# A change to a kernel

A Trainium2 kernel in raw Bass. Each change is traced through the code before it is run; then its result is given, and at the end why.

## The inputs

From the reference program:

~~~python
D_MODEL = 1024
BATCH = 1
SEQ = 512
DEPTH = 4
CHUNK = 64
N_META = 16
N_MIXERS = 3
N_POOL_LAYERS = (DEPTH + 2) // 3
N_DIFF_LAYERS = (DEPTH + 1) // 3
N_CONV_LAYERS = DEPTH // 3
POOL_WINDOWS = (2, 4, 8, 16)
POOL_GROUP = D_MODEL // len(POOL_WINDOWS)
DA_HEADS = 8
DA_HEAD_DIM = D_MODEL // (2 * DA_HEADS)
Q_BLOCK = 128
REL_BUCKETS = 32
REL_MAX_DIST = 128
CONV_WIDTH = 31
FFN_HIDDEN = ((8 * D_MODEL + 3 * 256 - 1) // (3 * 256)) * 256
RMS_EPS = 1e-6
LN_EPS = 1e-5
SUBLN_EPS = 1e-5
kernel_name = 'hybrid_pool_diffattn_conformer_trunk'
_drawn_inputs = setup_inputs
def setup_inputs(seed: int = 0) -> dict:
    key = jax.random.key(seed)
    ks = jax.random.split(key, 32)
    D, F = D_MODEL, FFN_HIDDEN
    return {
        'x': _normal(ks[0], (BATCH, SEQ, D), 1.0),
        'meta_tokens': _normal(ks[1], (N_META, D), 1.0),
        'norm_mix_g': 1.0 + _normal(ks[2], (DEPTH, D), 0.05),
        'norm_ffn_g': 1.0 + _normal(ks[3], (DEPTH, D), 0.05),
        'final_norm_g': 1.0 + _normal(ks[4], (D,), 0.05),
        'rel_bias_table': _normal(ks[5], (REL_BUCKETS, DA_HEADS), 0.5),
        'pool_w': _normal(ks[6], (N_POOL_LAYERS, len(POOL_WINDOWS), POOL_GROUP, POOL_GROUP), POOL_GROUP ** -0.5),
        'pool_b': _normal(ks[7], (N_POOL_LAYERS, D), 0.02),
        'pool_scale': 0.5 + _normal(ks[8], (N_POOL_LAYERS, D), 0.05),
        'attn_w_qkv': _normal(ks[9], (N_DIFF_LAYERS, D, 3 * D), D ** -0.5),
        'attn_w_o': _normal(ks[10], (N_DIFF_LAYERS, D, D), D ** -0.5),
        'attn_lambda_q1': _normal(ks[11], (N_DIFF_LAYERS, DA_HEAD_DIM), 0.1),
        'attn_lambda_k1': _normal(ks[12], (N_DIFF_LAYERS, DA_HEAD_DIM), 0.1),
        'attn_lambda_q2': _normal(ks[13], (N_DIFF_LAYERS, DA_HEAD_DIM), 0.1),
        'attn_lambda_k2': _normal(ks[14], (N_DIFF_LAYERS, DA_HEAD_DIM), 0.1),
        'attn_subln_g': 1.0 + _normal(ks[15], (N_DIFF_LAYERS, 2 * DA_HEAD_DIM), 0.05),
        'conv_w_in': _normal(ks[16], (N_CONV_LAYERS, D, 2 * D), D ** -0.5),
        'conv_b_in': _normal(ks[17], (N_CONV_LAYERS, 2 * D), 0.02),
        'conv_dw_w': _normal(ks[18], (N_CONV_LAYERS, CONV_WIDTH, D), CONV_WIDTH ** -0.5),
        'conv_dw_b': _normal(ks[19], (N_CONV_LAYERS, D), 0.02),
        'conv_ln_g': 1.0 + _normal(ks[20], (N_CONV_LAYERS, D), 0.05),
        'conv_ln_b': _normal(ks[21], (N_CONV_LAYERS, D), 0.02),
        'conv_w_out': _normal(ks[22], (N_CONV_LAYERS, D, D), D ** -0.5),
        'conv_b_out': _normal(ks[23], (N_CONV_LAYERS, D), 0.02),
        'ffn_w_gate': _normal(ks[24], (DEPTH, D, F), D ** -0.5),
        'ffn_w_up': _normal(ks[25], (DEPTH, D, F), D ** -0.5),
        'ffn_w_down': _normal(ks[26], (DEPTH, F, D), F ** -0.5),
    }
def setup_inputs(seed=0):
    import zlib
    import numpy as np
    out = dict(_drawn_inputs(seed))
    spreads = {}
    factors = {'conv_b_in': 6.062, 'conv_dw_b': 3.624, 'conv_ln_b': 6.416, 'conv_b_out': 4.35}
    for name, (base, spread) in spreads.items():
        noise = np.random.default_rng([zlib.crc32(name.encode()), seed]).standard_normal(out[name].shape)
        drawn = base * np.exp(spread * noise) if base else spread * noise
        out[name] = __import__('jax').numpy.asarray(drawn.astype(out[name].dtype))
    for name, factor in factors.items():
        out[name] = (out[name] * factor).astype(out[name].dtype)
    return out
~~~

## The kernel

This version passes the check below. Parts that the changes do not touch are left out, as marked.

~~~python
import math
from contextlib import ExitStack
import numpy as np
import concourse.bass as bass
from concourse import mybir
F32 = mybir.dt.float32
F32R = mybir.dt.float32r
I32 = mybir.dt.int32
ALU = mybir.AluOpType
ACT = mybir.ActivationFunctionType
ds = bass.ds
P = 128
D = 1024
SEQ = 512
META = 16
TOK = META + SEQ
HALF = TOK // 2
NB = D // P
NF = 2816 // P
HEADS = 8
HEAD_DIM = 64
BUCKETS = 32
MAX_DIST = 128
CHUNK = 64
TAPS = 31
TENSOR_TAPS = 13
UPAD = TAPS - 1
WINDOWS = (2, 4, 8, 16)
PADW = META + TOK
QT = SEQ // P
RMS_EPS, LN_EPS, SUBLN_EPS = 1e-6, 1e-5, 1e-5
LAM_INIT = 0.8 - 0.6 * math.exp(-0.3 * 1)
SLOT = 1024
SLOTS = 4
DOWN_SPLIT = (6, 6, 5, 5)
MASKED = -1e30
LOWEST = -3e38
RSQRT_SEED = 0x5F3759DF
REL0 = -(TOK - 1)
REL_N = P - REL0
REL_PITCH = 656
# ... lines 42 to 44 left out
ROWS = 64
(R_POOL0, R_FFN0, R_ATTN, R_FFN1, R_CONV, R_LN, R_FFN2, R_POOL3, R_FFN3, R_FINAL) = range(10)
SUMS_BY_TENSOR = (R_POOL0, R_LN)
(H_IN, H_POOL0, H_FFN0, H_ATTN, H_FFN1, H_CONV, H_FFN2, H_POOL3, H_FFN3) = range(9)
def t5_bucket(rel):
    half, exact = BUCKETS // 2, BUCKETS // 4
    n = abs(rel)
    if n >= exact:
        ratio = np.log(np.float32(n) / np.float32(exact)) / np.float32(math.log(MAX_DIST / exact))
        n = min(exact + int(np.float32(ratio * np.float32(half - exact))), half - 1)
    return n + (half if rel > 0 else 0)
def bucket_runs():
    runs = []
    for i in range(REL_N):
        b = t5_bucket(REL0 + i)
        if runs and runs[-1][2] == b:
            runs[-1][1] += 1
        else:
            runs.append([i, 1, b])
    return runs
def plan():
    cols, first = [], {}
    def phase(name, sizes):
        first[name] = len(cols)
        cols.extend(sizes)
        assert len(cols) % SLOTS == 0
# ... lines 71 to 83 left out
    def __init__(self, nc, offset, end):
        self.nc, self.offset, self.end = nc, offset, end
    def __call__(self, name, shape, dt=F32):
        tensor = self.nc.alloc_sbuf_tensor_at(name, shape, dt, offset=self.offset)
        self.offset += -(-4 * int(np.prod(shape[1:])) // 32) * 32
        assert self.offset <= self.end, (name, self.offset - self.end)
        return tensor
class Memory:
    def __init__(self, nc, ctx):
# ... lines 93 to 95 left out
        ctx.enter_context(nc.sbuf_tensor("arena", [P, words], F32))
        new = Placer(nc, base, end)
# ... lines 98 to 109 left out
        self.square = new("square", [P, TOK])
# ... lines 111 to 118 left out
        keep = new.offset
        new = Placer(nc, keep, end)
        self.x_rows = new("x_rows", [P, QT, D])
        self.meta_rows = new("meta_rows", [META, D])
        self.vec_rows = new("vec_rows", [ROWS, D])
        self.lam_rows = new("lam_rows", [P, 4, HEAD_DIM])
        self.lam_prod = new("lam_prod", [P, HEAD_DIM])
        self.table = new("table", [HEADS, BUCKETS])
        self.rel = new("rel", [HEADS, REL_PITCH])
        self.x_square = new("x_square", [P, 2, TOK])
        self.pool_y = new("pool_y", [P, 2, PADW])
        self.pool_s0 = new("pool_s0", [P, 2, PADW])
        self.pool_s1 = new("pool_s1", [P, 2, PADW])
        self.pooled = new("pooled", [P, 2 * TOK])
        self.pool_t = new("pool_t", [P, 2, TOK])
        new = Placer(nc, keep, end)
        self.hid_hi = new("hid_hi", [P, NF * TOK], F32R)
        self.hid_lo = new("hid_lo", [P, NF * TOK], F32R)
        self.gate = new("gate", [P, TOK])
# ... lines 138 to 140 left out
        new = Placer(nc, keep, end)
# ... lines 142 to 171 left out
        new = Placer(nc, keep, end)
        self.cv_a = new("cv_a", [P, TOK])
        self.cv_gate = new("cv_gate", [P, TOK])
        self.cv_sig = new("cv_sig", [P, TOK])
        self.cv_u = new("cv_u", [P, UPAD + TOK])
        self.cv_odd = new("cv_odd", [P, TOK])
        self.cv = new("cv", [P, NB * TOK])
        self.cv_sum = new("cv_sum", [P, TOK])
        self.cv_mean = new("cv_mean", [P, TOK])
        self.cv_square = new("cv_square", [P, 2, TOK])
        self.u_hi = new("u_hi", [P, 2, UPAD + TOK], F32R)
        self.u_lo = new("u_lo", [P, 2, UPAD + TOK], F32R)
        self.vec_hi = new("vec_hi", [P, NB * ROWS], F32R)
        self.vec_lo = new("vec_lo", [P, NB * ROWS], F32R)
        conv_at = new.offset
        self.cv_hi = new("cv_hi", [P, NB * TOK], F32R)
        self.cv_lo = new("cv_lo", [P, NB * TOK], F32R)
        new = Placer(nc, conv_at, new.offset)
        self.tap_hi = new("tap_hi", [P, 2, TENSOR_TAPS, P], F32R)
        self.tap_lo = new("tap_lo", [P, 2, TENSOR_TAPS, P], F32R)
        new = Placer(nc, y_at, end)
        self.out_rows = new("out_rows", [P, QT, D])
        self.gain_rows = new("gain_rows", [P, D])
class Semaphores:
    def __init__(self, sem):
# ... lines 197 to 214 left out
        self.h_ready = sem("h_ready")
        self.sumsq_ready = sem("sumsq_ready")
        self.token_sums = sem("token_sums")
# ... lines 218 to 239 left out
        self.weights_ready = sem("weights_ready")
        self.turned = sem("turned")
        self.turned_hi = sem("turned_hi")
        self.turned_lo = sem("turned_lo")
        self.pv_done = sem("pv_done")
        self.o_copied = sem("o_copied")
        self.o_squares = sem("o_squares")
        self.o_scaled = sem("o_scaled")
        self.square_ready = sem("square_ready")
        self.square_used = sem("square_used")
        self.sig_ready = sem("sig_ready")
        self.vec_hi_ready = sem("vec_hi_ready")
        self.vec_lo_ready = sem("vec_lo_ready")
        self.u_ready = sem("u_ready")
        self.u_hi_ready = sem("u_hi_ready")
        self.u_lo_ready = sem("u_lo_ready")
        self.taps_ready = sem("taps_ready")
        self.conv_done = sem("conv_done")
        self.cv_ready = sem("cv_ready")
        self.cv_summed = sem("cv_summed")
        self.cv_sums = sem("cv_sums")
        self.cv_centred = sem("cv_centred")
        self.cv_scaled = sem("cv_scaled")
        self.cv_silu_ready = sem("cv_silu_ready")
# ... lines 264 to 267 left out
def wait(eng, sem, value):
    if not (isinstance(value, int) and value <= 0):
        eng.wait_ge(sem, value)
def pool_sums(r):
    return sum(x not in SUMS_BY_TENSOR for x in range(r))
def turn_number(h, what):
    if isinstance(h, int) and h == 1:
        return {"v": 0, "w0": 1, "w1": 2, "w2": 3}[what]
    if isinstance(h, int) and h == HEADS + 1:
        return 6 * h - 8 + {"w3": 0, "o": 1}[what]
    return h * 6 + ({"w3": 0, "v": 1, "o": 2, "w0": 3, "w1": 4, "w2": 5}[what] - 8)
def wt_at(j):
    return P * (j * (j + 1) // 2)
def trunk(nc, a, out):
# ... lines 282 to 284 left out
    with ctx:
        m = Memory(nc, ctx)
        s = Semaphores(lambda name: ctx.enter_context(nc.semaphore(name)))
        raw_in = [ctx.enter_context(nc.semaphore(f"raw_in{i}")) for i in range(SLOTS)]
        ps = ctx.enter_context(nc.psum_tensor("ps", [P, 8, 512], F32))
        rel_dram = nc.dram_tensor("rel_scratch", [HEADS, P, REL_PITCH], F32, kind="Internal").ap()
        def vec_col(row, block):
            return m.vec[:, ds(block * ROWS + row, 1)]
        def blk(t, d, t0=0, n=TOK):
            return t[:, ds(d * TOK + t0, n)]
        def halves(ap):
            return ap.rearrange("p (b n) -> p b n", b=2)
        def banks(b, half):
            return ps[:, b:b + 2, 0:half]
        block = ctx.enter_context(nc.Block())
        @block.sync
        def _(sp):
# ... lines 302 to 313 left out
            sp.dma_start(m.vec_rows[ROW_SUBLN:ROW_SUBLN + 1, 0:P], a["attn_subln_g"]).then_inc(s.vec_in, 16)
            def load(off, i, per, src, at_col, width):
                slot = off % SLOTS
                sp.dma_start(m.w_raw[:, slot, at_col:at_col + width].rearrange("p (k c) -> p k c", k=src.shape[1]),
                             src).then_inc(raw_in[slot], 16)
            def free(off, i, per):
                if off >= SLOTS:
                    sp.wait_ge(s.lo_ready, off + i * per - SLOTS + 1)
            def columns(w, rows0, n_rows, c):
                return w[rows0:rows0 + n_rows, ds(c, P)].rearrange("(k p) c -> p k c", p=P)
            def load_pool(name, j):
                for g in range(4):
                    free(first[name] + g, 0, 0)
                    load(first[name] + g, 0, 0, a["pool_w"][j, g].rearrange("(k p) c -> p k c", p=P), 0, 512)
            def load_pairs(name, w0, w1, n):
                t0 = first[name]
                with sp.Fori(0, n // 2) as i:
                    for c in range(4):
                        free(t0 + c, i, 4)
                        load(t0 + c, i, 4, columns((w0, w1)[c % 2], 0, D, i * (2 * P) + (c // 2) * P), 0, SLOT)
            def load_out(name, w, split, per_round):
                t0 = first[name]
                per = per_round * len(split)
                with sp.Fori(0, NB // per_round) as i:
                    for c in range(per):
                        k0, n = sum(split[:c % len(split)]), split[c % len(split)]
                        free(t0 + c, i, per)
                        load(t0 + c, i, per, columns(w, k0 * P, n * P, i * (per_round * P) + (c // len(split)) * P),
                             0, n * P)
            def load_ffn(layer):
                load_pairs(f"up{layer}", a["ffn_w_gate"][layer], a["ffn_w_up"][layer], NF)
                load_out(f"down{layer}", a["ffn_w_down"][layer], DOWN_SPLIT, 2)
# ... lines 346 to 377 left out
        def _(pool):
# ... lines 379 to 388 left out
            def sum_squares(r, hn):
                wait(pool, s.token_sums, r)
                wait(pool, s.rstd_sums, r)
                pool.memset(m.sumsq[:, :], 0.0)
                with pool.Fori(0, NB) as d:
                    pool.wait_ge(s.h_ready, d + (NB * hn + 1))
                    src = blk(m.h, d)
                    pool.tensor_tensor(m.square[:, :], src, src, ALU.mult)
                    pool.drain()
                    pool.tensor_tensor(m.sumsq[:, :], m.sumsq[:, :], m.square[:, :], ALU.add)\
                        .then_inc(s.sumsq_ready, 1)
                    pool.drain()
# ... lines 401 to 426 left out
            with pool.Fori(0, NB) as d:
                pool.wait_ge(s.cv_ready, d + 1)
                pool.tensor_tensor(m.cv_sum[:, :], m.cv_sum[:, :], blk(m.cv, d), ALU.add).then_inc(s.cv_summed, 1)
                pool.drain()
            sum_squares(R_FFN2, H_CONV)
# ... lines 432 to 439 left out
        def _(pe):
            def chunk(bank, half, slot, col, x_hi, x_lo, begin, end):
                for w, xs in ((m.w_hi, (x_hi, x_lo)), (m.w_lo, (x_hi,))):
                    for n, x in enumerate(xs):
                        for hf in range(2):
                            mm = pe.matmul(ps[:, bank + hf, 0:half], w[:, slot, col:col + P], x(hf),
                                           start=begin and w is m.w_hi and n == 0, stop=end and w is m.w_lo)
                return mm
            def operand(t, k, t0, half):
                return lambda hf: t[:, k * TOK + t0 + hf * half:k * TOK + t0 + (hf + 1) * half]
            def sum_tokens(r, starts=(0, 128, 256, 384, TOK - P), bank=7):
                pe.wait_ge(s.sumsq_ready, NB * (pool_sums(r) + 1))
                for n, t in enumerate(starts):
                    mm = pe.matmul(ps[:, bank, n:n + 1], m.sumsq[:, t:t + P], m.ones[:, 0:1], start=True, stop=True)
                mm.then_inc(s.token_sums, 1)
            def sum_squares(r, square):
                nth = SUMS_BY_TENSOR.index(r)
                for d in range(NB):
                    pe.wait_ge(s.square_ready, NB * nth + d + 1)
                    for n, t in enumerate((0, 128, 256, 384, TOK - P)):
                        mm = pe.matmul(ps[:, 7, n * NB + d:n * NB + d + 1], square[:, d % 2, t:t + P],
                                       m.ones[:, 0:1], start=True, stop=True)
                    mm.then_inc(s.token_sums if d == NB - 1 else s.square_used, 1)
            def spread_rstd(r):
                pe.wait_ge(s.diag_ready, r + 1)
                for hf in range(2):
                    mm = pe.matmul(ps[:, 6 + hf, 0:HALF], m.ones[:, :], m.square[:, hf * HALF:(hf + 1) * HALF],
                                   start=True, stop=True)
                mm.then_inc(s.rstd_sums, 1)
            def pool_layer(name, r, hn):
                pe.wait_ge(s.h_ready, NB * hn)
                if r in SUMS_BY_TENSOR:
                    sum_squares(r, m.x_square)
                else:
                    sum_tokens(r)
                spread_rstd(r)
                for g in range(4):
                    t = first[name] + g
                    base = 4 * (g % 2)
                    pe.wait_ge(s.lo_ready, t + 1)
                    pe.wait_ge(s.pooled_lo_ready, 4 * (name == "pool3") + g + 1)
                    if g == 1:
                        pe.wait_ge(s.rstd_ready, r + 1)
                    if g >= 2:
                        pe.wait_ge(s.h_ready, NB * hn + 2 * (g - 1))
                    for mo in range(2):
                        for k in range(2):
                            mm = chunk(base + 2 * mo, HALF, t % SLOTS, k * 2 * P + mo * P,
                                       operand(m.y_hi, 2 * g + k, 0, HALF), operand(m.y_lo, 2 * g + k, 0, HALF),
                                       k == 0, k == 1)
                    mm.then_inc(s.tile_used, 1)
            def convolve(c, par):
                pe.wait_ge(s.taps_ready, c + 1)
                pe.wait_ge(s.u_lo_ready, c + 1)
                for tap in range(TENSOR_TAPS):
                    for n, (w, u) in enumerate(((m.tap_hi, m.u_hi), (m.tap_hi, m.u_lo), (m.tap_lo, m.u_hi))):
                        for hf in range(2):
                            mm = pe.matmul(ps[:, 4 * par + 2 + hf, 0:HALF], w[:, par, tap, :],
                                           u[:, par, tap + hf * HALF:tap + (hf + 1) * HALF],
                                           start=tap == 0 and n == 0, stop=tap == TENSOR_TAPS - 1 and n == 2)
                mm.then_inc(s.conv_done, 1)
            def pair_layer(name, n, e0, r, yn, hn, t0, half, conv=False):
                tile0 = first[name]
                def pairs(i, head):
                    for par in range(2):
                        base = 4 * par
                        if head:
                            pe.wait_ge(s.h_ready, NB * hn + 7 + par)
                        else:
                            pe.wait_ge(s.pairs_read, i * 2 + (e0 + par - 1))
                        for c in range(2):
# ... lines 511 to 522 left out
                            if head and par == 0:
                                if c == 0:
                                    pe.wait_ge(s.h_ready, NB * (hn + 1))
                                    sum_tokens(r)
                                else:
# ... lines 528 to 533 left out
                if conv:
                    convolve(n - 1, 1)
            def out_layer(name, hn, x_hi, x_lo, split, per_round, ready, ready0, entry, t0=0, half=HALF):
                tile0 = first[name]
                per = per_round * len(split)
                def round_of(i, head):
                    for g in range(per_round):
# ... lines 541 to 543 left out
                        else:
                            pe.wait_ge(s.h_ready, i * per_round + (NB * hn + g - 1))
                        k = 0
                        for c, n in enumerate(split):
                            t = tile0 + g * len(split) + c
                            pe.wait_ge(s.lo_ready, i * per + (t + 1))
                            for kk in range(n):
                                if head and g == 0:
                                    pe.wait_ge(ready, ready0 + k + 1)
                                mm = chunk(base, half, t % SLOTS, kk * P, operand(x_hi, k, t0, half),
                                           operand(x_lo, k, t0, half), k == 0, k == sum(split) - 1)
# ... lines 555 to 559 left out
            def ffn(layer, r, yn, hn, t0=0, half=HALF):
                e0 = NF * layer + (NB if layer >= 2 else 0)
                pair_layer(f"up{layer}", NF, e0, r, yn, hn, t0, half)
                out_layer(f"down{layer}", hn + 1, m.hid_hi, m.hid_lo, DOWN_SPLIT, 2, s.hidden_ready, NF * layer,
                          [(s.pairs_read, e0 + NF - 1), (s.pairs_read, e0 + NF)], t0, half)
            def project(h, c, k0, k1):
                head = isinstance(h, int) and h == 0
                tile0 = first["attn"]
                if k0 == 0:
                    if head and c == 0:
                        pe.wait_ge(s.h_ready, NB * H_FFN0 + 7)
                    elif c == 2:
                        pe.wait_ge(s.qkv_read, h * 3 + 1)
# ... lines 573 to 585 left out
            def score(h, j):
                wait(pe, s.scores_read, h * 5 + j)
                q0 = META + j * P if j < QT else 0
                keys = META + (j + 1) * P if j < QT else META
                for c in range(2):
                    rows = slice(c * HEAD_DIM, (c + 1) * HEAD_DIM)
                    for b, k0, k1 in ((4 + c, 0, min(keys, 512)), (6 + c, 512, keys)):
                        if k1 > k0:
                            for n, (q, k) in enumerate(((m.q_hi, m.k_hi), (m.q_lo, m.k_hi), (m.q_hi, m.k_lo))):
                                mm = pe.matmul(ps[:, b, 0:k1 - k0], q[rows, q0:q0 + P], k[rows, k0:k1],
                                               start=n == 0, stop=n == 2)
                mm.then_inc(s.scores_done, 1)
            def turn_weights(h, j):
                w = (m.weights0, m.weights1)[j % 2]
                pe.wait_ge(s.weights_ready, h * 5 + (j + 1))
                for i in range(j + 1):
                    pe.transpose(ps[:, 7, i * P:(i + 1) * P], w[:, META + i * P:META + (i + 1) * P], m.ident[:, :])
                return pe.transpose(ps[:, 6, 0:P], w[:, 0:P], m.ident[:, :])
# ... lines 604 to 616 left out
            def turn_rows(rows, meta):
                for i, tile in enumerate(rows):
                    pe.transpose(ps[:, 7, i * P:(i + 1) * P], tile, m.ident[:, :])
                pe.transpose(ps[:, 6, 0:P], meta, m.ident[:, :]).then_inc(s.turned, 1)
            def banks67_free(h, what):
                wait(pe, s.turned_lo, turn_number(h, what))
            def attention_step(h, proj, mid, old):
# ... lines 624 to 643 left out
                if proj:
                    project(h, 0, 6, 8)
                    if isinstance(h, int) and h == 0:
                        pe.wait_ge(s.h_ready, NB * (H_FFN0 + 1))
                        sum_tokens(R_ATTN)
                if mid:
# ... lines 650 to 699 left out
            for d in range(NB):
                wait(pe, s.h_ready, d - 5)
                for i in range(QT):
                    mm = pe.transpose(ps[:, d % 6, i * P:(i + 1) * P], m.x_rows[:, i, d * P:(d + 1) * P],
# ... lines 704 to 734 left out
            ffn(3, R_FFN3, 5, H_POOL3, META, SEQ // 2)
            pe.wait_ge(s.h_ready, NB * (H_FFN3 + 1))
            for i in range(QT):
                if i == 3:
# ... lines 739 to 746 left out
        def ahead(name, n_groups, per_group, rounds):
            t0 = first[name]
            def tiles_of(last, g):
                shift = (rounds - 1) * (n_groups // rounds) * per_group if last else 0
                base = t0 + 2 + g * per_group
                return [(base + c, cols[base + c + shift] if base + c + shift < tiles else 0)
                        for c in range(per_group)]
            return tiles_of
        @block.scalar
        def _(act):
            def split_hi(t, i, per, n):
                if n == 0:
                    return
                slot = t % SLOTS
                act.wait_ge(raw_in[slot], (i * (per // SLOTS) + (t // SLOTS + 1)) * 16)
                if t >= SLOTS:
                    act.wait_ge(s.tile_used, i * per + (t - SLOTS + 1))
                act.activation(m.w_hi[:, slot, 0:n], m.w_raw[:, slot, 0:n], ACT.Copy).then_inc(s.hi_ready, 1)
            def y_hi(d, hn, yn, row, t0, n):
                act.wait_ge(s.h_ready, d + (NB * hn + 1))
                act.activation(blk(m.y_hi, d, t0, n), blk(m.h, d, t0, n), ACT.Copy, scale=vec_col(row, d))\
                   .then_inc(s.y_hi_ready, 1)
            def squares(r, ready, ready0, src, square):
                nth = SUMS_BY_TENSOR.index(r)
                for d in range(NB):
                    act.wait_ge(ready, ready0 + d + 1)
                    if d >= 2:
                        act.wait_ge(s.square_used, (NB - 1) * nth + d - 1)
                    act.activation(square[:, d % 2, :], blk(src, d), ACT.Square).then_inc(s.square_ready, 1)
            def rounds(name, groups, per_group, n_rounds, epilogue, peel=False):
                tiles_of = ahead(name, groups, per_group, n_rounds)
                per_round = groups // n_rounds
                def one(i, last):
                    for g in range(per_round):
                        for t, n in tiles_of(last, g):
                            split_hi(t, i, per_round * per_group, n)
                        epilogue(i * per_round + g)
                if peel:
                    one(0, False)
                with act.Fori(int(peel), n_rounds - 1) as i:
                    one(i, False)
                one(n_rounds - 1, True)
            def pool_layer(name, which, hn, yn, row, t0, n):
                tile0 = first[name]
                def pooled_hi(g):
                    act.wait_ge(s.pooled_ready, 4 * which + g + 1)
                    act.activation(m.y_hi[:, 2 * g * TOK:2 * (g + 1) * TOK], m.pooled[:, :], ACT.Copy)\
                       .then_inc(s.pooled_hi_ready, 1)
                pooled_hi(0)
                for g in range(4):
                    if g < 3:
                        pooled_hi(g + 1)
                    split_hi(tile0 + g + 2, 0, 0, cols[tile0 + g + 2])
                    for d in (2 * g, 2 * g + 1):
                        y_hi(d, hn, yn, row, t0, n)
            def ffn(layer, hn, yn, row, t0=0, n=TOK):
                f0 = NF * layer
                def pair(f):
                    act.wait_ge(s.gate_ready, f + (f0 + 1))
                    act.activation(m.silu[:, 0:n], m.gate[:, 0:n], ACT.Silu).then_inc(s.silu_ready, 1)
                    act.wait_ge(s.hid_ready, f + (f0 + 1))
                    act.activation(blk(m.hid_hi, f, t0, n), m.hid[:, 0:n], ACT.Copy).then_inc(s.hid_hi_ready, 1)
                rounds(f"up{layer}", NF, 2, NF // 2, pair)
                rounds(f"down{layer}", NB, 4, NB // 2,
                       lambda d: None if row is None else y_hi(d, hn, yn, row, 0, TOK))
            def exponentials(h, j):
                rows = P if j < QT else META
                keys = META + (j + 1) * P if j < QT else META
                act.wait_ge(s.scores_read, h * 5 + (j + 1))
                for c in range(2):
                    e = act.activation(m.scores[0:rows, c, 0:keys], m.scores[0:rows, c, 0:keys], ACT.Exp,
                                       bias=m.neg_max[0:rows, c:c + 1], accum_out=m.row_sum[0:rows, c:c + 1])
                e.then_inc(s.exps_ready, 1)
            def weights_hi(h, what, j):
                act.wait_ge(s.turned, turn_number(h, what) + 1)
                act.activation(m.wt_hi[:, wt_at(j):wt_at(j + 1)], ps[:, 7, 0:(j + 1) * P], ACT.Copy)
                e = act.activation(m.wtm_hi[:, j, :], ps[0:META, 6, 0:P], ACT.Copy)
                if j == 3:
                    e = act.activation(m.wtm_hi[:, QT, :], ps[0:META, 6, P:2 * P], ACT.Copy)
                e.then_inc(s.turned_hi, 1)
            def attention_step(h, proj, mid, old):
# ... lines 828 to 857 left out
                if old:
                    act.wait_ge(s.turned, turn_number(h, "o") + 1)
                    act.activation(blk(m.o_hi, h2, META, SEQ), ps[:, 7, :], ACT.Copy, scale=m.sub_gain[:, 0:1])
                    act.activation(blk(m.o_hi, h2, 0, META), ps[:, 6, 0:META], ACT.Copy, scale=m.sub_gain[:, 0:1])\
                       .then_inc(s.turned_hi, 1)
                if proj:
# ... lines 864 to 867 left out
                if proj:
                    split_hi(t0 + 5, h, 4, SLOT)
                if mid:
                    exponentials(h1, 3)
                    weights_hi(h, "w1", 1)
                    exponentials(h1, 4)
                    weights_hi(h, "w2", 2)
            for t in range(2):
                split_hi(t, 0, 0, cols[t])
            squares(R_POOL0, s.h_ready, 0, m.h, m.x_square)
            act.wait_ge(s.lam_sums, 1)
            act.activation(m.lam_s[:, 2:4], m.lam_s[:, 0:2], ACT.Exp).then_inc(s.lam_exps, 1)
            pool_layer("pool0", 0, H_POOL0, 0, ROW_FFN + 0, 0, TOK)
            ffn(0, H_FFN0, 1, ROW_MIX + 1)
            attention_step(0, True, False, False)
            attention_step(1, True, True, False)
            with act.Fori(2, HEADS) as h:
                attention_step(h, True, True, True)
            attention_step(HEADS, False, True, True)
# ... lines 887 to 899 left out
                    for dst, w in ((m.tap_hi, m.vec_hi), (m.tap_lo, m.vec_lo)):
                        e = act.activation(dst[:, par, tap, :], m.ident[:, :], ACT.Copy,
                                           scale=w[:, ds(c * ROWS + (ROW_DW + tap), 1)].bitcast(F32))
                e.then_inc(s.taps_ready, 1)
            conv_parity = [0]
            act.wait_ge(s.tile_used, first["conv_in"])
            act.activation(m.vec_hi[:, :], m.vec[:, :], ACT.Copy).then_inc(s.vec_hi_ready, 1)
            act.wait_ge(s.vec_lo_ready, 1)
            rounds("conv_in", NB, 2, NB // 2, conv_gate, True)
            squares(R_LN, s.cv_centred, 0, m.cv, m.cv_square)
            with act.Fori(0, NB) as c:
                act.wait_ge(s.cv_scaled, c + 1)
                act.activation(blk(m.cv, c), blk(m.cv, c), ACT.Silu, scale=vec_col(ROW_LNG, c),
                               bias=vec_col(ROW_LNB, c)).then_inc(s.cv_silu_ready, 1)
                act.wait_ge(s.cv_silu_ready, c + 1)
                act.activation(blk(m.cv_hi, c), blk(m.cv, c), ACT.Copy).then_inc(s.cv_hi_ready, 1)
            rounds("conv_out", NB, 1, 2, lambda d: y_hi(d, H_CONV, 4, ROW_FFN + 2, 0, TOK))
            ffn(2, None, None, None)
            pool_layer("pool3", 1, H_POOL3, 5, ROW_FFN + 3, 0, TOK)
            ffn(3, None, None, None, META, SEQ)
        @block.vector
        def _(dve):
            def split_lo(t, i, per, n):
                if n == 0:
                    return
                slot = t % SLOTS
                dve.wait_ge(s.hi_ready, i * per + (t + 1))
                dve.tensor_tensor(m.w_lo[:, slot, 0:n], m.w_raw[:, slot, 0:n],
                                  m.w_hi[:, slot, 0:n].bitcast(F32), ALU.subtract).then_inc(s.lo_ready, 1)
            def y_lo(d, yn, row, t0, n):
                dve.wait_ge(s.y_hi_ready, d + (NB * yn + 1))
                dve.scalar_tensor_tensor(out=blk(m.y_lo, d, t0, n), in0=blk(m.h, d, t0, n), scalar=vec_col(row, d),
                                         in1=blk(m.y_hi, d, t0, n).bitcast(F32), op0=ALU.mult, op1=ALU.subtract)\
                   .then_inc(s.y_ready, 1)
            def rsqrt(x, r, n):
# ... lines 935 to 937 left out
                dve.drain()
                dve.tensor_scalar(r.bitcast(I32), m.tok_i[:, 0:n], -1, RSQRT_SEED, ALU.mult, ALU.add)
                for _ in range(3):
                    dve.drain()
                    dve.scalar_tensor_tensor(out=t, in0=r, scalar=-0.5, in1=r, op0=ALU.mult, op1=ALU.mult)
                    dve.drain()
                    dve.tensor_tensor(t, t, x, ALU.mult)
                    dve.drain()
                    dve.scalar_tensor_tensor(out=r, in0=t, scalar=1.5, in1=r, op0=ALU.add, op1=ALU.mult)
                dve.drain()
            def rstd_of(r, eps, n=5, spread=True):
                dve.wait_ge(s.token_sums, r + 1)
                sums = ps[:, 7, 0:n]
                if r in SUMS_BY_TENSOR:
                    sums = m.tok_x[:, 0:n]
                    dve.tensor_reduce(out=sums, in_=ps[:, 7, 0:n * NB].rearrange("p (n d) -> p n d", d=NB),
                                      axis=mybir.AxisListType.X, op=ALU.add)
                    dve.drain()
                e = dve.tensor_scalar(m.tok_x[:, 0:n], sums, 1.0 / D, eps, ALU.mult, ALU.add)
                if not spread:
                    e.then_inc(s.rstd_ready, 1)
                rsqrt(m.tok_x[:, 0:n], m.tok_r[:, 0:n], n)
                if not spread:
                    return
                for i in range(QT):
                    dve.tensor_scalar(m.square[:, i * P:(i + 1) * P], m.ident[:, :], m.tok_r[:, i:i + 1], None,
                                      ALU.mult)
                dve.tensor_scalar(m.square[:, QT * P:TOK], m.ident[:, P - META:P], m.tok_r[:, QT:QT + 1], None,
                                  ALU.mult).then_inc(s.diag_ready, 1)
                dve.wait_ge(s.rstd_sums, r + 1)
                dve.tensor_copy(halves(m.rstd[:, :]), banks(6, HALF)).then_inc(s.rstd_ready, 1)
                dve.drain()
            def rounds(name, groups, per_group, n_rounds, epilogue, before=None):
                tiles_of = ahead(name, groups, per_group, n_rounds)
                per_round = groups // n_rounds
                def one(i, last, head=False):
                    for g in range(per_round):
                        for t, n in tiles_of(last, g):
                            split_lo(t, i, per_round * per_group, n)
                        if head and g == 0 and before:
                            before()
                        epilogue(i * per_round + g)
                begin = 0
                if before:
                    one(0, False, True)
                    begin = 1
                with dve.Fori(begin, n_rounds - 1) as i:
                    one(i, False)
                one(n_rounds - 1, True)
            def pool_layer(name, which, r, gain, hn, yn, row, t0, n):
                tile0 = first[name]
                def pool_group(g):
                    win = WINDOWS[g]
                    dve.drain()
                    for b in range(2):
                        dve.scalar_tensor_tensor(out=m.pool_y[:, b, META:], in0=blk(m.h, 2 * g + b),
                                                 scalar=vec_col(gain, 2 * g + b), in1=m.rstd[:, :],
                                                 op0=ALU.mult, op1=ALU.mult)
                    dve.drain()
                    src = m.pool_y
                    for level in range(g + 1):
                        dst = (m.pool_s0, m.pool_s1)[level % 2]
                        back = 1 << level
                        dve.tensor_tensor(dst[:, :, META:], src[:, :, META:], src[:, :, META - back:PADW - back],
                                          ALU.add)
                        dve.drain()
                        src = dst
                    pooled = m.pooled[:, :].rearrange("p (b n) -> p b n", b=2)
                    dve.scalar_tensor_tensor(out=pooled[:, :, win - 1:], in0=src[:, :, META + win - 1:],
                                             scalar=1.0 / win, in1=m.pool_y[:, :, META + win - 1:],
                                             op0=ALU.mult, op1=ALU.subtract)
                    short = slice(META, META + win - 1)
                    for b in range(2):
                        dve.tensor_tensor(src[:, b, short], src[:, b, short], m.inv_count[:, 0:win - 1], ALU.mult)
                    dve.drain()
                    dve.tensor_tensor(pooled[:, :, 0:win - 1], src[:, :, short], m.pool_y[:, :, short],
                                      ALU.subtract).then_inc(s.pooled_ready, 1)
                    both = slice(2 * g * TOK, 2 * (g + 1) * TOK)
                    dve.wait_ge(s.pooled_hi_ready, 4 * which + g + 1)
                    dve.tensor_tensor(m.y_lo[:, both], m.pooled[:, :], m.y_hi[:, both].bitcast(F32), ALU.subtract)\
                       .then_inc(s.pooled_lo_ready, 1)
                def residual(g):
                    dve.wait_ge(s.tile_used, tile0 + g + 1)
                    for b in range(2):
                        d = 2 * g + b
                        dve.tensor_scalar(halves(m.pool_t[:, b, :]), banks(4 * (g % 2) + 2 * b, HALF),
                                          vec_col(ROW_POOL_B + which, d), vec_col(ROW_POOL_S + which, d),
                                          ALU.add, ALU.mult)
                    dve.drain()
                    for b in range(2):
                        d = 2 * g + b
                        dve.tensor_tensor(blk(m.h, d), blk(m.h, d), m.pool_t[:, b, :], ALU.add)\
                           .then_inc(s.h_ready, 1)
                    for b in range(2):
                        y_lo(2 * g + b, yn, row, t0, n)
                rstd_of(r, RMS_EPS)
                pool_group(0)
                for g in range(4):
                    if g < 3:
                        pool_group(g + 1)
                    split_lo(tile0 + g + 2, 0, 0, cols[tile0 + g + 2])
                    residual(g)
            def out_rounds(name, per_group, n_rounds, half, t0, bank_bias, yn, row):
                def add(d):
                    t = first[name]
                    dve.wait_ge(s.tile_used, d * per_group + (t + per_group))
# ... lines 1044 to 1048 left out
                    else:
                        e = dve.scalar_tensor_tensor(out=hd, in0=banks(base, half), scalar=vec_col(bank_bias, d),
                                                     in1=hd, op0=ALU.add, op1=ALU.add)
                    e.then_inc(s.h_ready, 1)
                    if row is not None:
                        y_lo(d, yn, row, 0, TOK)
# ... lines 1055 to 1102 left out
            def combine(h, j):
# ... lines 1104 to 1114 left out
                dve.scalar_tensor_tensor(out=w[0:rows, 0:keys], in0=m.scores[0:rows, 1, 0:keys],
                                         scalar=m.row_scale[0:rows, 0:1], in1=m.scores[0:rows, 0, 0:keys],
                                         op0=ALU.mult, op1=ALU.add).then_inc(s.weights_ready, 1)
            def weights_lo(h, what, j):
                dve.wait_ge(s.turned_hi, turn_number(h, what) + 1)
                at = slice(wt_at(j), wt_at(j + 1))
                dve.tensor_tensor(m.wt_lo[:, at], ps[:, 7, 0:(j + 1) * P], m.wt_hi[:, at].bitcast(F32), ALU.subtract)
                e = dve.tensor_tensor(m.wtm_lo[:, j, :], ps[0:META, 6, 0:P], m.wtm_hi[:, j, :].bitcast(F32),
                                      ALU.subtract)
                if j == 3:
                    e = dve.tensor_tensor(m.wtm_lo[:, QT, :], ps[0:META, 6, P:2 * P],
                                          m.wtm_hi[:, QT, :].bitcast(F32), ALU.subtract)
                e.then_inc(s.turned_lo, 1)
            def read_projection(h, c, x, scale):
                dve.wait_ge(s.tile_used, h * 4 + (first["attn"] + (1, 2, 4)[c]))
                dve.scalar_tensor_tensor(out=halves(x[:, :]), in0=banks((0, 2, 0)[c], HALF), scalar=scale,
                                         in1=halves(m.rstd[:, :]), op0=ALU.mult, op1=ALU.mult)\
                   .then_inc(s.qkv_read, 1)
# ... lines 1133 to 1199 left out
                    read_projection(h, 2, m.v, 1.0)
            for t in range(2):
                split_lo(t, 0, 0, cols[t])
            dve.wait_ge(s.rows_turned, 1)
            dve.tensor_copy(m.h[:, :].rearrange("p (d n) -> p d n", d=NB)[:, :, 0:META],
                            ps[:, 6, 0:NB * META].rearrange("p (d n) -> p d n", d=NB))
            for d in range(NB):
                dve.wait_ge(s.rows_turned, d + 2)
                dve.tensor_copy(blk(m.h, d, META, SEQ), ps[:, d % 6, :]).then_inc(s.h_ready, 1)
            dve.wait_ge(s.rows_turned, NB + 2)
            dve.tensor_copy(m.vec[:, :], ps[:, 7, :]).then_inc(s.vec_ready, 1)
            dve.wait_ge(s.lam_in, 16 * 4)
            for n in range(2):
                dve.drain()
                e = dve.tensor_tensor_reduce(out=m.lam_prod[:, :], in0=m.lam_rows[:, 2 * n, :],
                                             in1=m.lam_rows[:, 2 * n + 1, :], scale=1.0, scalar=0.0, op0=ALU.mult,
                                             op1=ALU.add, accum_out=m.lam_s[:, n:n + 1])
            e.then_inc(s.lam_sums, 1)
            dve.tensor_scalar(m.sub_gain[:, :], vec_col(ROW_SUBLN, 0), 1.0 - LAM_INIT, None, ALU.mult)
            dve.wait_ge(s.lam_exps, 1)
            dve.scalar_tensor_tensor(out=m.neg_lam[:, :], in0=m.lam_s[:, 3:4], scalar=-LAM_INIT,
                                     in1=m.lam_s[:, 2:3], op0=ALU.add, op1=ALU.subtract)
            pool_layer("pool0", 0, R_POOL0, ROW_MIX + 0, H_POOL0, 0, ROW_FFN + 0, 0, TOK)
            ffn(0, R_FFN0, 1, ROW_MIX + 1)
            attention_step(0, True, False, False)
            attention_step(1, True, True, False)
            with dve.Fori(2, HEADS) as h:
                attention_step(h, True, True, True)
            attention_step(HEADS, False, True, True)
# ... lines 1229 to 1235 left out
            def add_products(c, par):
                dve.wait_ge(s.conv_done, c + 1)
                dve.tensor_tensor(halves(blk(m.cv, c)), banks(4 * par + 2, HALF), halves(blk(m.cv, c)), ALU.add)\
                   .then_inc(s.cv_ready, 1)
            def conv_block(c):
# ... lines 1241 to 1250 left out
                dve.scalar_tensor_tensor(out=m.cv_u[:, UPAD:], in0=m.cv_a[:, :], scalar=vec_col(ROW_CONV_IN, c),
                                         in1=m.cv_sig[:, :], op0=ALU.add, op1=ALU.mult).then_inc(s.u_ready, 1)
                dve.drain()
                sums = (blk(m.cv, c), m.cv_odd[:, :])
                for n, tap in enumerate(range(TENSOR_TAPS, TAPS)):
# ... lines 1256 to 1265 left out
                    if n == 3:
                        dve.wait_ge(s.u_hi_ready, c + 1)
                        dve.tensor_tensor(m.u_lo[:, par, :], m.cv_u[:, :], m.u_hi[:, par, :].bitcast(F32),
                                          ALU.subtract).then_inc(s.u_lo_ready, 1)
                    if n == 9 and not (isinstance(c, int) and c == 0):
                        add_products(c - 1, 1 - par)
                dve.drain()
                dve.tensor_tensor(sums[0], sums[0], sums[1], ALU.add)
            def conv_start():
                dve.memset(m.cv_u[:, 0:UPAD], 0.0)
                rstd_of(R_CONV, RMS_EPS)
            rounds("conv_in", NB, 2, NB // 2, conv_block, conv_start)
            dve.drain()
            add_products(NB - 1, 1)
            dve.wait_ge(s.cv_sums, 1)
            dve.tensor_scalar(halves(m.cv_mean[:, :]), banks(4, HALF), 1.0 / D, None, ALU.mult)
            dve.drain()
            for c in range(NB):
                dve.tensor_tensor(blk(m.cv, c), blk(m.cv, c), m.cv_mean[:, :], ALU.subtract)\
                   .then_inc(s.cv_centred, 1)
            rstd_of(R_LN, LN_EPS)
            for c in range(NB):
                dve.tensor_tensor(blk(m.cv, c), blk(m.cv, c), m.rstd[:, :], ALU.mult).then_inc(s.cv_scaled, 1)
            for c in range(NB):
                dve.wait_ge(s.cv_hi_ready, c + 1)
                dve.tensor_tensor(blk(m.cv_lo, c), blk(m.cv, c), blk(m.cv_hi, c).bitcast(F32), ALU.subtract)\
                   .then_inc(s.cv_lo_ready, 1)
            out_rounds("conv_out", 1, 2, HALF, 0, ROW_CONV_OUT, 4, ROW_FFN + 2)
            ffn(2, R_FFN2, None, None)
            dve.wait_ge(s.pool_ready, 1)
# ... lines 1296 to 1305 left out
INPUTS = """x meta_tokens norm_mix_g norm_ffn_g final_norm_g rel_bias_table pool_w pool_b pool_scale
# ... lines 1307 to 1309 left out
def kernel(**inputs):
    import concourse.bacc as bacc
    from concourse.bass_utils import run_bass_kernel_spmd
    nc = bacc.Bacc("TRN2", target_bir_lowering=False, num_devices=1)
    arrays, a = {}, {}
    for name in INPUTS:
        arrays[f"in_{name}"] = np.ascontiguousarray(inputs[name])
        a[name] = nc.dram_tensor(f"in_{name}", arrays[f"in_{name}"].shape, F32, kind="ExternalInput").ap()
    out = nc.dram_tensor("out_rows_dram", (1, SEQ, D), F32, kind="ExternalOutput").ap()
    trunk(nc, a, out)
    r = run_bass_kernel_spmd(nc, [arrays], core_ids=[0])
    return r.results[0]["out_rows_dram"]
~~~

## The check

Each version is built for the chip and then run in the instruction-level simulator with its race detector on. The run must end, and the outputs must be finite and agree with the reference within bounds. A version can fail by a data race, a semaphore race, a deadlock, NaN or inf, wrong values, a read of memory that it has not written, or a refusal by the build. The simulator fills memory that was never written with NaN and refuses most reads of bytes that still belong to an earlier tile. The race detector takes semaphore waits and drains, with what follows from them, as order. Queue order serves between TensorE's matmuls and transposes, except in the row-tile case below; on another engine it does not order a compute instruction's write after an earlier compute instruction's read, whatever the distance. It also counts as data races, when nothing orders them, two engines on one PSUM bank and 32-partition quadrant, reads included; two matmuls from different row tiles of one tiling mode into one bank and quadrant; and two Pool instructions in which different Q7 cores both read or both write the same 16 partitions, the cores being counted from each operand's start partition. A wait on an engine's compute instruction covers its earlier compute instructions. Most reads of SBUF or PSUM bytes last written under another tensor's name are refused, padding included.

## Change 1, to the kernel above

~~~diff
--- before.py
+++ after.py
@@ -16,6 +16,7 @@
 TOK = META + SEQ
 HALF = TOK // 2
 NB = D // P
+PAIRS = NB // 2
 NF = 2816 // P
 HEADS = 8
 HEAD_DIM = 64
@@ -125,7 +126,7 @@
         self.lam_prod = new("lam_prod", [P, HEAD_DIM])
         self.table = new("table", [HEADS, BUCKETS])
         self.rel = new("rel", [HEADS, REL_PITCH])
-        self.x_square = new("x_square", [P, 2, TOK])
+        self.x_square = new("x_square", [P, NB, TOK])
         self.pool_y = new("pool_y", [P, 2, PADW])
         self.pool_s0 = new("pool_s0", [P, 2, PADW])
         self.pool_s1 = new("pool_s1", [P, 2, PADW])
@@ -178,7 +179,7 @@
         self.cv = new("cv", [P, NB * TOK])
         self.cv_sum = new("cv_sum", [P, TOK])
         self.cv_mean = new("cv_mean", [P, TOK])
-        self.cv_square = new("cv_square", [P, 2, TOK])
+        self.cv_square = new("cv_square", [P, NB, TOK])
         self.u_hi = new("u_hi", [P, 2, UPAD + TOK], F32R)
         self.u_lo = new("u_lo", [P, 2, UPAD + TOK], F32R)
         self.vec_hi = new("vec_hi", [P, NB * ROWS], F32R)
@@ -246,7 +247,7 @@
         self.o_squares = sem("o_squares")
         self.o_scaled = sem("o_scaled")
         self.square_ready = sem("square_ready")
-        self.square_used = sem("square_used")
+        self.square_pairs = sem("square_pairs")
         self.sig_ready = sem("sig_ready")
         self.vec_hi_ready = sem("vec_hi_ready")
         self.vec_lo_ready = sem("vec_lo_ready")
@@ -454,12 +455,12 @@
                 mm.then_inc(s.token_sums, 1)
             def sum_squares(r, square):
                 nth = SUMS_BY_TENSOR.index(r)
-                for d in range(NB):
-                    pe.wait_ge(s.square_ready, NB * nth + d + 1)
+                for j in range(PAIRS):
+                    pe.wait_ge(s.square_pairs, PAIRS * nth + j + 1)
                     for n, t in enumerate((0, 128, 256, 384, TOK - P)):
-                        mm = pe.matmul(ps[:, 7, n * NB + d:n * NB + d + 1], square[:, d % 2, t:t + P],
+                        mm = pe.matmul(ps[:, 7, n * PAIRS + j:n * PAIRS + j + 1], square[:, 2 * j, t:t + P],
                                        m.ones[:, 0:1], start=True, stop=True)
-                    mm.then_inc(s.token_sums if d == NB - 1 else s.square_used, 1)
+                mm.then_inc(s.token_sums, 1)
             def spread_rstd(r):
                 pe.wait_ge(s.diag_ready, r + 1)
                 for hf in range(2):
@@ -766,13 +767,10 @@
                 act.wait_ge(s.h_ready, d + (NB * hn + 1))
                 act.activation(blk(m.y_hi, d, t0, n), blk(m.h, d, t0, n), ACT.Copy, scale=vec_col(row, d))\
                    .then_inc(s.y_hi_ready, 1)
-            def squares(r, ready, ready0, src, square):
-                nth = SUMS_BY_TENSOR.index(r)
+            def squares(ready, ready0, src, square):
                 for d in range(NB):
                     act.wait_ge(ready, ready0 + d + 1)
-                    if d >= 2:
-                        act.wait_ge(s.square_used, (NB - 1) * nth + d - 1)
-                    act.activation(square[:, d % 2, :], blk(src, d), ACT.Square).then_inc(s.square_ready, 1)
+                    act.activation(square[:, d, :], blk(src, d), ACT.Square).then_inc(s.square_ready, 1)
             def rounds(name, groups, per_group, n_rounds, epilogue, peel=False):
                 tiles_of = ahead(name, groups, per_group, n_rounds)
                 per_round = groups // n_rounds
@@ -874,7 +872,7 @@
                     weights_hi(h, "w2", 2)
             for t in range(2):
                 split_hi(t, 0, 0, cols[t])
-            squares(R_POOL0, s.h_ready, 0, m.h, m.x_square)
+            squares(s.h_ready, 0, m.h, m.x_square)
             act.wait_ge(s.lam_sums, 1)
             act.activation(m.lam_s[:, 2:4], m.lam_s[:, 0:2], ACT.Exp).then_inc(s.lam_exps, 1)
             pool_layer("pool0", 0, H_POOL0, 0, ROW_FFN + 0, 0, TOK)
@@ -906,8 +904,8 @@
             act.activation(m.vec_hi[:, :], m.vec[:, :], ACT.Copy).then_inc(s.vec_hi_ready, 1)
             act.wait_ge(s.vec_lo_ready, 1)
             rounds("conv_in", NB, 2, NB // 2, conv_gate, True)
-            squares(R_LN, s.cv_centred, 0, m.cv, m.cv_square)
-            with act.Fori(0, NB) as c:
+            squares(s.cv_centred, 0, m.cv, m.cv_square)
+            for c in range(NB):
                 act.wait_ge(s.cv_scaled, c + 1)
                 act.activation(blk(m.cv, c), blk(m.cv, c), ACT.Silu, scale=vec_col(ROW_LNG, c),
                                bias=vec_col(ROW_LNB, c)).then_inc(s.cv_silu_ready, 1)
@@ -945,12 +943,16 @@
                     dve.drain()
                     dve.scalar_tensor_tensor(out=r, in0=t, scalar=1.5, in1=r, op0=ALU.add, op1=ALU.mult)
                 dve.drain()
+            def add_squares(r, j, square):
+                dve.wait_ge(s.square_ready, NB * SUMS_BY_TENSOR.index(r) + 2 * j + 2)
+                a, b = square[:, 2 * j, :], square[:, 2 * j + 1, :]
+                dve.tensor_tensor(a, a, b, ALU.add).then_inc(s.square_pairs, 1)
             def rstd_of(r, eps, n=5, spread=True):
                 dve.wait_ge(s.token_sums, r + 1)
                 sums = ps[:, 7, 0:n]
                 if r in SUMS_BY_TENSOR:
                     sums = m.tok_x[:, 0:n]
-                    dve.tensor_reduce(out=sums, in_=ps[:, 7, 0:n * NB].rearrange("p (n d) -> p n d", d=NB),
+                    dve.tensor_reduce(out=sums, in_=ps[:, 7, 0:n * PAIRS].rearrange("p (n j) -> p n j", j=PAIRS),
                                       axis=mybir.AxisListType.X, op=ALU.add)
                     dve.drain()
                 e = dve.tensor_scalar(m.tok_x[:, 0:n], sums, 1.0 / D, eps, ALU.mult, ALU.add)
@@ -1206,6 +1208,9 @@
             for d in range(NB):
                 dve.wait_ge(s.rows_turned, d + 2)
                 dve.tensor_copy(blk(m.h, d, META, SEQ), ps[:, d % 6, :]).then_inc(s.h_ready, 1)
+                if d >= 3 and d % 2 == 1:
+                    add_squares(R_POOL0, d // 2 - 1, m.x_square)
+            add_squares(R_POOL0, PAIRS - 1, m.x_square)
             dve.wait_ge(s.rows_turned, NB + 2)
             dve.tensor_copy(m.vec[:, :], ps[:, 7, :]).then_inc(s.vec_ready, 1)
             dve.wait_ge(s.lam_in, 16 * 4)
@@ -1283,6 +1288,9 @@
             for c in range(NB):
                 dve.tensor_tensor(blk(m.cv, c), blk(m.cv, c), m.cv_mean[:, :], ALU.subtract)\
                    .then_inc(s.cv_centred, 1)
+                if c >= 3 and c % 2 == 1:
+                    add_squares(R_LN, c // 2 - 1, m.cv_square)
+            add_squares(R_LN, PAIRS - 1, m.cv_square)
             rstd_of(R_LN, LN_EPS)
             for c in range(NB):
                 dve.tensor_tensor(blk(m.cv, c), blk(m.cv, c), m.rstd[:, :], ALU.mult).then_inc(s.cv_scaled, 1)
~~~

### Trace

1. Hunks in order.
- `PAIRS = NB // 2` is 4.
- `x_square` and `cv_square` grow from two blocks to eight, which moves every tensor placed after them.
- `square_used` becomes `square_pairs`.
- PE `sum_squares` makes 4 trips, reads block `2 * j`, and writes bank 7 columns `n * PAIRS + j`.
- ACT `squares` loses `r` and its wait, and writes block `d`.
- Its two callers change, and the silu loop becomes a Python `range`.
- DVE gains `add_squares`, and the reduction reads 20 columns.
- The prologue and the conv centring loop call `add_squares`.

2. Space in the pool layout, in bytes from `keep`. x_rows 16384, meta_rows 4096, vec_rows 4096, lam_rows 1024, lam_prod 256, table 128 and rel 2624 come to 28608. x_square takes 8·528·4 = 16896, up to 45504. pool_y, pool_s0 and pool_s1 are 4352 each, up to 58560. pooled ends at 62784 and pool_t at 67008. The FFN layout from the same `keep` has hid_hi and hid_lo of 46464 each plus gate, 95040 in all, so this one fits below it.

3. Space in the conv layout. cv_a, cv_gate and cv_sig 6336; cv_u 2240; cv_odd 2112; cv 16896; cv_sum and cv_mean 4224; cv_square 16896, ending at 48704. u_hi and u_lo 8960 reach 57664. vec_hi and vec_lo 4096 reach 61760, which is `conv_at`. cv_hi and cv_lo add 33792, giving 95552. That is 512 above the end of gate. Some FFN tensors follow gate in left-out lines. For the whole partition: w_raw, w_hi and w_lo are 49152, h, y_hi and y_lo 50688, and rstd, square and sumsq 6336; with ident, ones and vec that is about 109 KB. Adding 95552 gives about 205000 against roughly 212992 usable (the Trainium skill, SBUF, about 208 KiB). The unseen small tensors keep this from being exact. If silu and hid follow gate, the FFN layout already reaches 99264 and bounds the new end.

4. Do the moved pool tensors meet live bytes? At pool0, x_square holds 28608 to 45504, and nothing else of that layout lies there. ffn0 writes hid_lo block 0 at 46464, over pool_y. The DVE reads of pool_y in `pool_group(3)` precede `dve.drain()` in `residual` and in rstd work. ACT's read of `pooled` is covered by `pooled_hi_ready`, on which DVE waits. Before pool3, the pads are written by left-out Pool lines. Previously pool_s1's pad began at 41536, inside hid_hi block 19, which belongs to the last down tile (k 17 to 21). So whatever ordering passed already covered the last tile. The new pads lie in hid_hi block 21 and low hid_lo blocks, also read no later than that tile.

5. Do the moved conv tensors meet live bytes? vec_hi is written after `act.wait_ge(s.tile_used, first["conv_in"])`, so every earlier tile's hid reads are finished; u_hi, the taps and cv_hi come later on ACT. cv_u and cv_sum do not move. tap_hi and tap_lo are 26624 bytes together, less than 33792, so their Placer assertion holds. cv_lo block 7 spans 93440 to 95552, over gate and 512 bytes of its successor. It is written long after ffn1's epilogues, and PE reads it in conv_out. ffn2's gate value comes from PE's later up tiles, whose completion covers the cv_lo reads. The gate is rewritten under its own name before ACT reads it.

6. Does the lost `square_used` wait guard anything? It protected reuse of `d % 2`. With `square[:, d, :]`, d = 0 to 7 are distinct blocks, each written once per use. Nothing is left for it to protect.

7. Counts. ACT adds 8 to `square_ready` at pool0. The waits of `2 * j + 2` are 2, 4, 6, 8. At R_LN nth is 1, so the waits are 10, 12, 14, 16. DVE is the only incrementer of `square_pairs`, and PE waits 1 to 4, then 5 to 8. `token_sums` still gets one increment, after the loop, on the last matmul of j = 3. Only one engine increments each semaphore.

8. Does the prologue lock? The first add comes at d = 3 with j = 0 and needs two squares, hence h_ready 2, and 4 are already issued. At d = 5, j = 1 needs 4; at d = 7, j = 2 needs 6; the call after the loop needs 8, with h_ready at 8. ACT first splits two tiles, which wait only on `raw_in` since t < SLOTS, then meets only h_ready. PE's transposes wait `d - 5`, and none waits for a square pair. The chain ends.

9. Bank 7 in the prologue: DVE copies `ps[:, 7, :]` into vec after the adds, and PE then writes bank 7. Does moving the copy later expose it? Formerly PE's wait on `square_ready` followed only from h_ready and did not cover that copy either, so the passing code's order must come from elsewhere, in left-out PE lines. `vec_ready` is still raised by the copy itself, and the adds before it depend on nothing from PE beyond the row turns. Such a wait keeps its force and makes no cycle.

10. The conv side. At c = 3 DVE has issued cv_centred 4, and j = 0 needs ACT's blocks 0 and 1, which need cv_centred 1 and 2. c = 5 and c = 7 repeat this with j = 1 and 2, and the last call takes j = 3. ACT arrives after `rounds("conv_in", ...)`, whose waits are on conv tiles, PE's convolution and DVE work already behind it. PE's bank 7 writes must follow DVE's `add_products(NB - 1, 1)`, which reads banks 6 and 7. `square_pairs` is raised by later DVE instructions, so it covers that read. The later DVE scaling of cv follows ACT's reads through `square_ready` 16.

11. The add itself: `dve.tensor_tensor(a, a, b, ALU.add)` has two fp32 SBUF inputs at partition 0, and output identical to the first input. That is legal, with no shifted overlap. ACT wrote both blocks, and the wait for 2j+2 covers both. PE reads only block 2j after the increment. The local name `a` stays inside the function.

12. Arithmetic: column `n * 4 + j` holds tokens of tile n over blocks 2j and 2j+1. n = 4, j = 3 gives 19, and 0:20 viewed as (n j) reduces j to five sums. Each matmul has start=True and nothing accumulates, so cleared written-bits do not matter. `1.0 / D` remains right.

13. The silu loop with Python ints: waits on cv_scaled, then on its own cv_silu_ready, take values 1 to 8, as in the dynamic loop. `ds(block * ROWS + row, 1)` already serves integer blocks elsewhere.

14. Weighing: no fault was found. The riskiest new access is PE's read of `square[:, 2 * j, t:t + P]` after an in-place DVE add; `pe.wait_ge(s.square_pairs, PAIRS * nth + j + 1)` closes it. What remains uncertain is the exact space total and left-out lines that might depend on the moved offsets. The forecast is a pass.

Verdict before the run: it passes the check (chance of passing: 88 in 100).

### Result

The version passed the check.

## Why change 1 passed

A near version deadlocked:

~~~text
DeadlockException: Deadlock detected!
simulate(): machine quiescent with 9 timeline(s) still parked — deadlock:
  Core 0: PE waits for DVE, DVE waits for ACT, ACT waits for PE.
  The program has branches, so an instruction said to be still to come may never run.
  Core 0: PE is stuck at I-1148 (EventSemaphore, just before kernel.py:462): vec_ready (Sem109) is 0 and must be >= 1. DVE I-9921 (TensorCopy, kernel.py:1219) would add 1, but comes 2 instructions after I-9917, where DVE is stuck.
[cut]
~~~

From that version to this one (the hunks that bear on the fault; 2 others are left out):

~~~diff
--- before.py
+++ after.py
@@ -127,5 +127,5 @@
         self.table = new("table", [HEADS, BUCKETS])
         self.rel = new("rel", [HEADS, REL_PITCH])
-        self.x_square = new("x_square", [P, 4, TOK])
+        self.x_square = new("x_square", [P, NB, TOK])
         self.pool_y = new("pool_y", [P, 2, PADW])
         self.pool_s0 = new("pool_s0", [P, 2, PADW])
@@ -249,5 +249,4 @@
         self.square_ready = sem("square_ready")
         self.square_pairs = sem("square_pairs")
-        self.square_used = sem("square_used")
         self.sig_ready = sem("sig_ready")
         self.vec_hi_ready = sem("vec_hi_ready")
@@ -460,7 +459,7 @@
                     pe.wait_ge(s.square_pairs, PAIRS * nth + j + 1)
                     for n, t in enumerate((0, 128, 256, 384, TOK - P)):
-                        mm = pe.matmul(ps[:, 7, n * PAIRS + j:n * PAIRS + j + 1], square[:, 2 * (j % 2), t:t + P],
+                        mm = pe.matmul(ps[:, 7, n * PAIRS + j:n * PAIRS + j + 1], square[:, 2 * j, t:t + P],
                                        m.ones[:, 0:1], start=True, stop=True)
-                    mm.then_inc(s.token_sums if j == PAIRS - 1 else s.square_used, 1)
+                mm.then_inc(s.token_sums, 1)
             def spread_rstd(r):
                 pe.wait_ge(s.diag_ready, r + 1)
@@ -769,11 +768,8 @@
                 act.activation(blk(m.y_hi, d, t0, n), blk(m.h, d, t0, n), ACT.Copy, scale=vec_col(row, d))\
                    .then_inc(s.y_hi_ready, 1)
-            def squares(r, ready, ready0, src, square):
-                nth = SUMS_BY_TENSOR.index(r)
+            def squares(ready, ready0, src, square):
                 for d in range(NB):
                     act.wait_ge(ready, ready0 + d + 1)
-                    if d >= 4:
-                        act.wait_ge(s.square_used, (PAIRS - 1) * nth + d // 2 - 1)
-                    act.activation(square[:, d % 4, :], blk(src, d), ACT.Square).then_inc(s.square_ready, 1)
+                    act.activation(square[:, d, :], blk(src, d), ACT.Square).then_inc(s.square_ready, 1)
             def rounds(name, groups, per_group, n_rounds, epilogue, peel=False):
                 tiles_of = ahead(name, groups, per_group, n_rounds)
@@ -877,5 +873,5 @@
             for t in range(2):
                 split_hi(t, 0, 0, cols[t])
-            squares(R_POOL0, s.h_ready, 0, m.h, m.x_square)
+            squares(s.h_ready, 0, m.h, m.x_square)
             act.wait_ge(s.lam_sums, 1)
             act.activation(m.lam_s[:, 2:4], m.lam_s[:, 0:2], ACT.Exp).then_inc(s.lam_exps, 1)
@@ -950,5 +946,5 @@
             def add_squares(r, j, square):
                 dve.wait_ge(s.square_ready, NB * SUMS_BY_TENSOR.index(r) + 2 * j + 2)
-                a, b = square[:, 2 * (j % 2), :], square[:, 2 * (j % 2) + 1, :]
+                a, b = square[:, 2 * j, :], square[:, 2 * j + 1, :]
                 dve.tensor_tensor(a, a, b, ALU.add).then_inc(s.square_pairs, 1)
             def rstd_of(r, eps, n=5, spread=True):
~~~

The place most easily broken is the prologue. DVE now waits for ACT's squares before it copies `m.vec`, and that copy raises `vec_ready`. The near version's message puts PE at a wait for `vec_ready` at 0. Its ring is PE on DVE, DVE on ACT, ACT on PE.

In that version ACT's `squares` had `if d >= 4: act.wait_ge(s.square_used, ...)`, because four blocks were reused through `d % 4`. PE raises `square_used` in `sum_squares`, which comes after its `vec_ready` wait. By count, ACT stops with `square_ready` at 4. The add of j = 2 needs 6, so DVE likely stops there. The copy that would raise `vec_ready` comes after it.

Here `square[:, d, :]` over `[P, NB, TOK]` gives each square its own block, so ACT needs no release from PE. `squares` waits only on `h_ready`. `square_ready` reaches 8, all four adds run, and `vec_ready` follows.

Before change 1, ACT did wait on `square_used`, but DVE waited for no square ahead of that copy, so there was no ring. The deciding rule comes from code and message: each engine stands at an unmet wait, and what follows on it cannot raise a semaphore.

On a chip. No chip run of this version is shown, and a pass in the simulator leaves that open.

The trace in hindsight. The forecast was right. Steps 6, 8 and 9 decided it: eight blocks need no reuse wait, the adds need `square_ready` 2, 4, 6 and 8 from an ACT that waits only on `h_ready`, and "the adds before it depend on nothing from PE beyond the row turns". Step 9 left PE's order behind the vec copy to left-out lines; the near run's message shows PE waiting there on `vec_ready`. Steps 3, 4 and 5 rested partly on left-out allocations and Pool lines; the pass settles the space total and the moved offsets for the check.

To carry over. When one engine gains a wait ahead of an increment that others need, follow that wait back through every engine. A buffer-release wait at the far end may depend on the very increment now delayed, and full buffering removes it.
